# Removal of the early-stop switch from the fused two-block kernel, across all five engine programs

A Trainium2 kernel in raw Bass, reviewed for correctness before it was run.

## The reference

~~~python
import math
import jax, jax.numpy as jnp
from jax import lax
import numpy as np
D_MODEL = 2048
BATCH = 1
SEQ = 256
DEPTH = 1
MIX_WIDTH = D_MODEL
DIFF_WIDTH = MIX_WIDTH // 2
MLA_WIDTH = MIX_WIDTH - DIFF_WIDTH
DH_DIFF = 64
DV_DIFF = 2 * DH_DIFF
H_DIFF = DIFF_WIDTH // DV_DIFF
QK_NOPE = 128
QK_ROPE = 64
QK_HEAD = QK_NOPE + QK_ROPE
V_MLA = 128
H_MLA = MLA_WIDTH // V_MLA
Q_LORA = 512
KV_LORA = 256
ROPE_THETA = 10000.0
D_FF = ((8 * D_MODEL + 3 * 256 - 1) // (3 * 256)) * 256
REL_BUCKETS = 32
REL_MAX_DIST = 128
Q_BLOCK = 128
EPS = 1e-6
Q_DIFF_COLS = H_DIFF * 2 * DH_DIFF
K_DIFF_COLS = H_DIFF * 2 * DH_DIFF
V_DIFF_COLS = H_DIFF * DV_DIFF
IN_COLS = Q_DIFF_COLS + K_DIFF_COLS + V_DIFF_COLS + Q_LORA + KV_LORA + QK_ROPE
def rms_norm(x, g):
    xf = x.astype(jnp.float32)
    y = xf * lax.rsqrt(jnp.mean(xf * xf, axis=-1, keepdims=True) + EPS)
    return (y * g.astype(jnp.float32)).astype(x.dtype)
def t5_bucket(rel):
    nb = REL_BUCKETS // 2
    max_exact = nb // 2
    base = jnp.where(rel > 0, nb, 0)
    n = jnp.abs(rel)
    nf = jnp.maximum(n, 1).astype(jnp.float32)
    large = max_exact + (jnp.log(nf / max_exact) / math.log(REL_MAX_DIST / max_exact)
                         * (nb - max_exact)).astype(jnp.int32)
    large = jnp.minimum(large, nb - 1)
    return base + jnp.where(n < max_exact, n, large)
def rope_tables(seq):
    pos = jnp.arange(seq, dtype=jnp.float32)
    inv = 1.0 / (ROPE_THETA ** (jnp.arange(0, QK_ROPE, 2, dtype=jnp.float32) / QK_ROPE))
    ang = pos[:, None] * inv[None, :]
    return jnp.cos(ang)[:, None, :], jnp.sin(ang)[:, None, :]
def rope_tail(x, cos, sin):
    nope, pe = x[..., :QK_NOPE], x[..., QK_NOPE:]
    half = QK_ROPE // 2
    x1, x2 = pe[..., :half], pe[..., half:]
    c, s = cos.astype(x.dtype), sin.astype(x.dtype)
    return jnp.concatenate([nope, x1 * c - x2 * s, x2 * c + x1 * s], axis=-1)
def to_blocks(t):
    b, s = t.shape[:2]
    return jnp.moveaxis(t.reshape(b, s // Q_BLOCK, Q_BLOCK, *t.shape[2:]), 1, 0)
def from_blocks(t):
    t = jnp.moveaxis(t, 0, 1)
    return t.reshape(t.shape[0], t.shape[1] * t.shape[2], *t.shape[3:])
def differential_attention(q, k, v, lam, rel_bias):
    s = q.shape[1]
    scale = DH_DIFF ** -0.5
    k_pos = jnp.arange(s, dtype=jnp.int32)
    lam32 = lam.astype(jnp.float32)
    def block(args):
        q_blk, i = args
        logits = jnp.einsum('bqhcd,bkhcd->bchqk', q_blk, k).astype(jnp.float32) * scale
        q_pos = i * Q_BLOCK + jnp.arange(Q_BLOCK, dtype=jnp.int32)
        bias = rel_bias[t5_bucket(k_pos[None, :] - q_pos[:, None])]
        logits = logits + jnp.transpose(bias, (2, 0, 1)).astype(jnp.float32)
        p = jax.nn.softmax(logits, axis=-1)
        a = (p[:, 0] - lam32 * p[:, 1]).astype(v.dtype)
        return jnp.einsum('bhqk,bkhe->bqhe', a, v)
    out = lax.map(block, (to_blocks(q), jnp.arange(s // Q_BLOCK, dtype=jnp.int32)))
    return from_blocks(out)
def latent_attention(q, k, v):
    scale = QK_HEAD ** -0.5
    def block(q_blk):
        logits = jnp.einsum('bqhd,bkhd->bhqk', q_blk, k).astype(jnp.float32) * scale
        p = jax.nn.softmax(logits, axis=-1).astype(v.dtype)
        return jnp.einsum('bhqk,bkhd->bqhd', p, v)
    return from_blocks(lax.map(block, to_blocks(q)))
def first_inputs(seed: int = 0) -> dict:
    key = jax.random.key(seed)
    ks = jax.random.split(key, 24)
    f32 = jnp.float32
    L = DEPTH
    def w(k, shape, fan_in, scale=1.0):
        return jax.random.normal(k, shape, f32) * (scale * fan_in ** -0.5)
    def gain(k, shape):
        return 1.0 + 0.02 * jax.random.normal(k, shape, f32)
    return {
        "x": jax.random.normal(ks[0], (BATCH, SEQ, D_MODEL), f32),
        "c": jax.random.normal(ks[1], (BATCH, D_MODEL), f32),
        "rel_bias": 0.5 * jax.random.normal(ks[2], (REL_BUCKETS, H_DIFF), f32),
        "w_ada": w(ks[3], (L, D_MODEL, 6 * D_MODEL), D_MODEL, 0.5),
        "b_ada": 0.1 * jax.random.normal(ks[4], (L, 6 * D_MODEL), f32),
        "g_norm1": gain(ks[5], (L, D_MODEL)),
        "w_in": w(ks[6], (L, D_MODEL, IN_COLS), D_MODEL),
        "g_q_diff": gain(ks[7], (L, DH_DIFF)),
        "g_k_diff": gain(ks[8], (L, DH_DIFF)),
        "lambda_vecs": 0.1 * jax.random.normal(ks[9], (L, 4, DH_DIFF), f32),
        "g_subln": gain(ks[10], (L, DV_DIFF)),
        "g_q_a": gain(ks[11], (L, Q_LORA)),
        "w_q_b": w(ks[12], (L, Q_LORA, H_MLA * QK_HEAD), Q_LORA),
        "g_kv_a": gain(ks[13], (L, KV_LORA)),
        "w_kv_b": w(ks[14], (L, KV_LORA, H_MLA * (QK_NOPE + V_MLA)), KV_LORA),
        "g_q_mla": gain(ks[15], (L, QK_HEAD)),
        "g_k_mla": gain(ks[16], (L, QK_HEAD)),
        "w_out": w(ks[17], (L, MIX_WIDTH, D_MODEL), MIX_WIDTH),
        "g_norm2": gain(ks[18], (L, D_MODEL)),
        "w_gate": w(ks[19], (L, D_MODEL, D_FF), D_MODEL),
        "w_up": w(ks[20], (L, D_MODEL, D_FF), D_MODEL),
        "w_down": w(ks[21], (L, D_FF, D_MODEL), D_FF),
    }
def first_block(x, c, rel_bias, w_ada, b_ada, g_norm1, w_in, g_q_diff, g_k_diff, lambda_vecs,
              g_subln, g_q_a, w_q_b, g_kv_a, w_kv_b, g_q_mla, g_k_mla, w_out,
              g_norm2, w_gate, w_up, w_down):
    b, s, _ = x.shape
    cos, sin = rope_tables(s)
    c_act = jax.nn.silu(c)
    for l in range(DEPTH):
        lambda_init = 0.8 - 0.6 * math.exp(-0.3 * l)
        mod = c_act @ w_ada[l] + b_ada[l]
        sh1, sc1, gt1, sh2, sc2, gt2 = [m[:, None, :] for m in jnp.split(mod, 6, axis=-1)]
        h = rms_norm(x, g_norm1[l]) * (1 + sc1) + sh1
        proj = h @ w_in[l]
        o = 0
        q_d = proj[..., o:o + Q_DIFF_COLS].reshape(b, s, H_DIFF, 2, DH_DIFF); o += Q_DIFF_COLS
        k_d = proj[..., o:o + K_DIFF_COLS].reshape(b, s, H_DIFF, 2, DH_DIFF); o += K_DIFF_COLS
        v_d = proj[..., o:o + V_DIFF_COLS].reshape(b, s, H_DIFF, DV_DIFF); o += V_DIFF_COLS
        cq = proj[..., o:o + Q_LORA]; o += Q_LORA
        ckv = proj[..., o:o + KV_LORA]; o += KV_LORA
        k_pe = proj[..., o:o + QK_ROPE]
        lv = lambda_vecs[l]
        lam = (jnp.exp(jnp.sum(lv[0] * lv[1])) - jnp.exp(jnp.sum(lv[2] * lv[3]))
               + lambda_init)
        q_d = rms_norm(q_d, g_q_diff[l])
        k_d = rms_norm(k_d, g_k_diff[l])
        a_out = differential_attention(q_d, k_d, v_d, lam, rel_bias)
        a_out = (rms_norm(a_out, g_subln[l]) * (1.0 - lambda_init)).reshape(b, s, DIFF_WIDTH)
        q_m = (rms_norm(cq, g_q_a[l]) @ w_q_b[l]).reshape(b, s, H_MLA, QK_HEAD)
        kv = (rms_norm(ckv, g_kv_a[l]) @ w_kv_b[l]).reshape(b, s, H_MLA, QK_NOPE + V_MLA)
        k_nope, v_m = kv[..., :QK_NOPE], kv[..., QK_NOPE:]
        k_m = jnp.concatenate(
            [k_nope, jnp.broadcast_to(k_pe[:, :, None, :], (b, s, H_MLA, QK_ROPE))], axis=-1)
        q_m = rope_tail(rms_norm(q_m, g_q_mla[l]), cos, sin)
        k_m = rope_tail(rms_norm(k_m, g_k_mla[l]), cos, sin)
        b_out = latent_attention(q_m, k_m, v_m).reshape(b, s, MLA_WIDTH)
        mix = jnp.concatenate([a_out, b_out], axis=-1) @ w_out[l]
        x = x + gt1 * mix
        h2 = rms_norm(x, g_norm2[l]) * (1 + sc2) + sh2
        ffn = (jax.nn.silu(h2 @ w_gate[l]) * (h2 @ w_up[l])) @ w_down[l]
        x = x + gt2 * ffn
    return x
MIX_WIDTH_2 = D_MODEL
GROUP_WIDTH = MIX_WIDTH_2 // 4
HEAD_DIM = 128
N_HEADS_PER_MIXER = GROUP_WIDTH // HEAD_DIM
CHUNK = 128
SHORT_CONV = 3
CONFORMER_CONV = 31
POOL_WINDOWS = (2, 4, 8, 16)
POOL_GROUP = GROUP_WIDTH // len(POOL_WINDOWS)
D_FF_2 = ((8 * D_MODEL // 3 + 255) // 256) * 256
PLE_DIM = 256
A_COLS = 2 * GROUP_WIDTH
B_COLS = 3 * GROUP_WIDTH
C_COLS = 2 * GROUP_WIDTH
D_COLS = GROUP_WIDTH
IN_COLS_2 = A_COLS + B_COLS + C_COLS + D_COLS
def _rms(x, g):
    xf = x.astype(jnp.float32)
    y = xf * lax.rsqrt(jnp.mean(xf * xf, axis=-1, keepdims=True) + EPS)
    return (y * g.astype(jnp.float32)).astype(x.dtype)
def _ln(x, g, b):
    xf = x.astype(jnp.float32)
    mu = jnp.mean(xf, axis=-1, keepdims=True)
    xc = xf - mu
    var = jnp.mean(xc * xc, axis=-1, keepdims=True)
    y = xc * lax.rsqrt(var + EPS) * g.astype(jnp.float32) + b.astype(jnp.float32)
    return y.astype(x.dtype)
def _causal_dwconv(x, w):
    k, c = w.shape
    return lax.conv_general_dilated(
        x, w[:, None, :].astype(x.dtype), window_strides=(1,), padding=[(k - 1, 0)],
        dimension_numbers=("NWC", "WIO", "NWC"), feature_group_count=c)
def _mixer_sgu(z, ln_g, ln_b, w_s, b_s):
    bsz, s, _ = z.shape
    n = s // CHUNK
    z = jax.nn.gelu(z)
    u, v = jnp.split(z, 2, axis=-1)
    v = _ln(v.reshape(bsz, s, N_HEADS_PER_MIXER, HEAD_DIM), ln_g, ln_b)
    v = v.reshape(bsz, n, CHUNK, N_HEADS_PER_MIXER, HEAD_DIM)
    mask = jnp.tril(jnp.ones((CHUNK, CHUNK), dtype=bool))
    wm = jnp.where(mask[None], w_s, jnp.zeros((), w_s.dtype))
    sp = jnp.einsum("hts,bnshd->bnthd", wm, v) + b_s.T[:, :, None]
    out = u.reshape(bsz, n, CHUNK, N_HEADS_PER_MIXER, HEAD_DIM) * sp
    return out.reshape(bsz, s, GROUP_WIDTH)
def _mixer_shortconv(z, conv_w):
    h, bg, cg = jnp.split(z, 3, axis=-1)
    return bg * _causal_dwconv(cg * h, conv_w)
def _mixer_conformer(z, conv_w, conv_b, ln_g, ln_b):
    a, g = jnp.split(z, 2, axis=-1)
    h = a * jax.nn.sigmoid(g)
    h = _causal_dwconv(h, conv_w) + conv_b
    h = _ln(h, ln_g, ln_b)
    return jax.nn.silu(h)
def _mixer_pool(z, pool_w, pool_scale):
    bsz, s, _ = z.shape
    zg = z.reshape(bsz, s, len(POOL_WINDOWS), POOL_GROUP)
    cs = jnp.cumsum(zg.astype(jnp.float32), axis=1)
    pos = jnp.arange(1, s + 1, dtype=jnp.int32)
    pooled = []
    for gi, w in enumerate(POOL_WINDOWS):
        c = cs[:, :, gi]
        lagged = jnp.pad(c, ((0, 0), (w, 0), (0, 0)))[:, :s]
        count = jnp.minimum(pos, w).astype(jnp.float32)
        pooled.append((c - lagged) / count[None, :, None])
    pooled = jnp.stack(pooled, axis=2).astype(z.dtype) - zg
    out = jnp.einsum("bsgc,gcd->bsgd", pooled, pool_w).reshape(bsz, s, GROUP_WIDTH)
    return out * pool_scale
def second_inputs(seed: int = 0) -> dict:
    key = jax.random.key(seed)
    ks = jax.random.split(key, 24)
    f = jnp.float32
    L, D, G, H, hd = DEPTH, D_MODEL, GROUP_WIDTH, N_HEADS_PER_MIXER, HEAD_DIM
    nrm = lambda k, shape, scale: jax.random.normal(k, shape, f) * scale
    gain = lambda k, shape: 1.0 + 0.05 * jax.random.normal(k, shape, f)
    return {
        "x": jax.random.normal(ks[0], (BATCH, SEQ, D), f),
        "p": jax.random.normal(ks[1], (DEPTH, BATCH, SEQ, PLE_DIM), f),
        "norm_mix_g": gain(ks[2], (L, D)),
        "w_in": nrm(ks[3], (L, D, IN_COLS_2), D ** -0.5),
        "sgu_ln_g": gain(ks[4], (L, H, hd)),
        "sgu_ln_b": nrm(ks[5], (L, H, hd), 0.02),
        "sgu_w": nrm(ks[6], (L, H, CHUNK, CHUNK), CHUNK ** -0.5),
        "sgu_b": gain(ks[7], (L, H, CHUNK)),
        "sc_conv_w": nrm(ks[8], (L, SHORT_CONV, G), SHORT_CONV ** -0.5),
        "cf_conv_w": nrm(ks[9], (L, CONFORMER_CONV, G), CONFORMER_CONV ** -0.5),
        "cf_conv_b": nrm(ks[10], (L, G), 0.02),
        "cf_ln_g": gain(ks[11], (L, G)),
        "cf_ln_b": nrm(ks[12], (L, G), 0.02),
        "pool_w": nrm(ks[13], (L, len(POOL_WINDOWS), POOL_GROUP, POOL_GROUP), POOL_GROUP ** -0.5),
        "pool_scale": 0.5 + 0.1 * jax.random.normal(ks[14], (L, G), f),
        "w_out": nrm(ks[15], (L, MIX_WIDTH_2, D), MIX_WIDTH_2 ** -0.5),
        "norm_ffn_g": gain(ks[16], (L, D)),
        "w_gate": nrm(ks[17], (L, D, D_FF_2), D ** -0.5),
        "w_up": nrm(ks[18], (L, D, D_FF_2), D ** -0.5),
        "w_down": nrm(ks[19], (L, D_FF_2, D), D_FF_2 ** -0.5),
        "norm_ple_g": gain(ks[20], (L, D)),
        "w_ple_gate": nrm(ks[21], (L, D, D), D ** -0.5),
        "w_ple_proj": nrm(ks[22], (L, PLE_DIM, D), PLE_DIM ** -0.5),
        "final_norm_g": gain(ks[23], (D,)),
    }
def second_block(x, p, norm_mix_g, w_in, sgu_ln_g, sgu_ln_b, sgu_w, sgu_b, sc_conv_w,
              cf_conv_w, cf_conv_b, cf_ln_g, cf_ln_b, pool_w, pool_scale, w_out,
              norm_ffn_g, w_gate, w_up, w_down, norm_ple_g, w_ple_gate, w_ple_proj,
              final_norm_g):
    h = x
    split_at = [A_COLS, A_COLS + B_COLS, A_COLS + B_COLS + C_COLS]
    for i in range(DEPTH):
        y = _rms(h, norm_mix_g[i])
        z = y @ w_in[i]
        za, zb, zc, zd = jnp.split(z, split_at, axis=-1)
        oa = _mixer_sgu(za, sgu_ln_g[i], sgu_ln_b[i], sgu_w[i], sgu_b[i])
        ob = _mixer_shortconv(zb, sc_conv_w[i])
        oc = _mixer_conformer(zc, cf_conv_w[i], cf_conv_b[i], cf_ln_g[i], cf_ln_b[i])
        od = _mixer_pool(zd, pool_w[i], pool_scale[i])
        h = h + jnp.concatenate([oa, ob, oc, od], axis=-1) @ w_out[i]
        y = _rms(h, norm_ffn_g[i])
        h = h + (jax.nn.silu(y @ w_gate[i]) * (y @ w_up[i])) @ w_down[i]
        y = _rms(h, norm_ple_g[i])
        h = h + jax.nn.sigmoid(y @ w_ple_gate[i]) * (p[i] @ w_ple_proj[i])
    return _rms(h, final_norm_g)
def setup_inputs(seed=0):
    out = dict(first_inputs(seed))
    for name, value in second_inputs(seed + 1).items():
        if name != "x":
            out[name + "_2"] = value
    return out
def reference(
    x, c, rel_bias, w_ada, b_ada, g_norm1, w_in, g_q_diff, g_k_diff, lambda_vecs, g_subln,
    g_q_a, w_q_b, g_kv_a, w_kv_b, g_q_mla, g_k_mla, w_out, g_norm2, w_gate, w_up, w_down, p_2,
    norm_mix_g_2, w_in_2, sgu_ln_g_2, sgu_ln_b_2, sgu_w_2, sgu_b_2, sc_conv_w_2, cf_conv_w_2,
    cf_conv_b_2, cf_ln_g_2, cf_ln_b_2, pool_w_2, pool_scale_2, w_out_2, norm_ffn_g_2, w_gate_2,
    w_up_2, w_down_2, norm_ple_g_2, w_ple_gate_2, w_ple_proj_2, final_norm_g_2,
):
    x = first_block(
        x, c, rel_bias, w_ada, b_ada, g_norm1, w_in, g_q_diff, g_k_diff, lambda_vecs, g_subln,
        g_q_a, w_q_b, g_kv_a, w_kv_b, g_q_mla, g_k_mla, w_out, g_norm2, w_gate, w_up, w_down,
    )
    return second_block(
        x, p_2, norm_mix_g_2, w_in_2, sgu_ln_g_2, sgu_ln_b_2, sgu_w_2, sgu_b_2, sc_conv_w_2,
        cf_conv_w_2, cf_conv_b_2, cf_ln_g_2, cf_ln_b_2, pool_w_2, pool_scale_2, w_out_2,
        norm_ffn_g_2, w_gate_2, w_up_2, w_down_2, norm_ple_g_2, w_ple_gate_2, w_ple_proj_2,
        final_norm_g_2,
    )
_drawn_inputs = setup_inputs
def setup_inputs(seed=0):
    import zlib
    import numpy as np
    out = dict(_drawn_inputs(seed))
    spreads = {}
    factors = {'g_norm1': 8.0,
     'g_q_diff': 8.0,
     'g_k_diff': 8.0,
     'lambda_vecs': 8.0,
     'g_subln': 24.021,
     'g_q_a': 8.0,
     'g_kv_a': 8.0,
     'g_q_mla': 8.0,
     'g_k_mla': 8.0,
     'g_norm2': 7.48,
     'sgu_ln_g_2': 49.6,
     'sgu_ln_b_2': 200.0,
     'sgu_b_2': 37.192,
     'cf_conv_b_2': 86.373,
     'cf_ln_g_2': 200.0,
     'cf_ln_b_2': 200.0,
     'norm_ple_g_2': 200.0,
     'norm_mix_g_2': 5.242,
     'pool_w_2': 3.689,
     'pool_scale_2': 8.0,
     'norm_ffn_g_2': 8.0,
     'p_2': 8.0,
     'w_ple_gate_2': 8.0,
     'w_ple_proj_2': 8.0}
    for name, (base, spread) in spreads.items():
        noise = np.random.default_rng([zlib.crc32(name.encode()), seed]).standard_normal(out[name].shape)
        drawn = base * np.exp(spread * noise) if base else spread * noise
        out[name] = __import__('jax').numpy.asarray(drawn.astype(out[name].dtype))
    for name, factor in factors.items():
        out[name] = (out[name] * factor).astype(out[name].dtype)
    return out
~~~

## The kernel before

This version passed the check below.

Parts that the change does not touch are left out, as marked.

~~~python
import math
from contextlib import ExitStack
import concourse.bass as bass
import numpy as np
from concourse import mybir
F32 = mybir.dt.float32
F32R = mybir.dt.float32r
I32 = mybir.dt.int32
ALU = mybir.AluOpType
ACT = mybir.ActivationFunctionType
AX = mybir.AxisListType
P = 128
S = 256
TT = S // P
D = 2048
KT = D // P
NW = 512
PK = 2
UP = KT // PK
DFF = 5632
FFN_STEPS = DFF // NW
RAW, SPLIT, ADA = 4, 2, 4
HEADS = 8
DH = 64
NOPE, ROPE, QK = 128, 64, 192
VW = 128
LAMBDA_INIT = 0.8 - 0.6 * math.exp(-0.3 * 0)
EPS = 1e-6
REL_BUCKETS, REL_MAX_DIST = 32, 128
GELU_C = math.sqrt(2.0 / math.pi)
CONF_TAPS, SHORT_TAPS = 31, 3
POOL_WINDOWS = (2, 4, 8, 16)
# ... lines 33 to 63 left out
FIRST, PIECES = stages()
IN1_ORDER = (6, 7)
IN2_ORDER = (5, 6, 0, 1, 2, 3, 4, 7)
def build(nc, io):
    with ExitStack() as ctx:
        def sem(name):
            return ctx.enter_context(nc.semaphore(name))
# ... lines 71 to 162 left out
        ps = ctx.enter_context(nc.psum_tensor("ps", [P, 8, NW], F32))
        rel_dram = nc.dram_tensor("rel_dram", (HEADS, P, 2 * S), F32, kind="Internal").ap()
# ... lines 165 to 202 left out
        ada_view = io["w_ada"].rearrange("(k p) n -> p k n", p=P)
        def sp_block2(sp, piece):
            def units(name, view, order):
                for n, u in enumerate(order):
                    for j in range(UP):
                        p = FIRST[name] + n * UP + j
                        if name == "in2" and (n, j) == (0, RAW):
                            sp.wait_ge(x_ready, 2)
                            for dst, key in ((sgu_g, "sgu_ln_g_2"), (sgu_b, "sgu_ln_b_2")):
                                sp.dma_start(dst[:, :], bass.AP(io[key].tensor, 0, [[0, P], [1, NW]])).then_inc(block2_landed, 16)
                            sp.dma_start(sgu_rows[:, :, :], io["sgu_w_2"].rearrange("h t s -> t h s")).then_inc(block2_landed, 16)
                            sp.dma_start(pool_w[:, :, :], io["pool_w_2"].rearrange("g c d -> c g d")).then_inc(block2_landed, 16)
                            sp.dma_start(pool_m[:, :, :, :], io["pool_m"].rearrange("(t p) w s -> p t w s", p=P)).then_inc(block2_landed, 16)
                        piece(p, p % RAW, view, j, slice(u * NW, u * NW + NW))
            units("in2", w2_view["w_in_2"], IN2_ORDER)
            units("out2", w2_view["w_out_2"], range(4))
            def before_ffn2():
                sp.wait_ge(x_ready, 3)
                sp.dma_start(p_rows[:, :, :], io["p_2"].rearrange("b (t p) c -> p (b t) c", p=P)
                             if len(io["p_2"].shape) == 3 else io["p_2"].rearrange("(t p) c -> p t c", p=P)).then_inc(p_landed, 16)
                sp.dma_start(final_g[:, :], bass.AP(io["final_norm_g_2"].tensor, 0, [[0, P], [1, D]])).then_inc(final_landed, 16)
            sp_ffn(sp, piece, "ffn2", w2_view["w_gate_2"], w2_view["w_up_2"], w2_view["w_down_2"], before_ffn2)
            for u in range(4):
# ... lines 226 to 229 left out
            for t in range(TT):
                sp.wait_ge(last_ready, t + 1)
                sp.dma_start(out[:, t, :], result[:, t, :]).then_inc(out_landed, 16)
            sp.wait_ge(out_landed, TT * 16)
        def sp_ffn(sp, piece, name, g_view, u_view, d_view, between=None):
            f = FIRST[name]
            for m in range(2 * UP):
                if m == RAW and between:
                    between()
                elif m == RAW:
                    sp.wait_ge(unit_read, N_OUT1)
                    sp.dma_start(gate[:, :], bass.AP(io["b_ada"].tensor, 5 * D, [[0, P], [1, D]])).then_inc(gate_landed, 16)
                piece(f + m, (f + m) % RAW, (g_view, u_view)[m // UP], m % UP, slice(0, NW))
            with sp.Fori(0, FFN_STEPS - 1) as i:
# ... lines 244 to 259 left out
        def _(sp):
            def piece(p, slot, view, j, cols, width=NW):
                if not isinstance(p, int) or p >= RAW:
                    sp.wait_ge(lo_ready, p - RAW + 1)
                k0 = j * PK
                sp.dma_start(raw[:, slot, :, 0:width], view[:, k0:k0 + PK, cols]).then_inc(raw_landed[slot], 16)
            def ada(n, slot, kt, first):
                if not isinstance(n, int) or n >= ADA:
                    sp.wait_ge(ada_used, n - ADA + 1)
                cols = slice(first + slot * 1024, first + slot * 1024 + 1024)
                src = ada_view[:, kt, cols] if isinstance(kt, int) else ada_view[:, bass.ds(kt, 1), cols].rearrange("p o n -> p (o n)")
                sp.dma_start(ada_raw[:, slot, :], src).then_inc(ada_landed[slot], 16)
            sp.dma_start(x[:, :, :], io["x"].rearrange("b (t p) d -> p (b t) d", p=P)).then_inc(x_landed, 16)
            sp.dma_start(gate[:, :], bass.AP(io["b_ada"].tensor, 2 * D, [[0, P], [1, D]])).then_inc(gate_landed, 16)
            for q in range(4):
                ada(q, q, 0, 0)
# ... lines 276 to 279 left out
            for n, u in enumerate(IN1_ORDER):
                width = NW if u == 6 else 832 - NW
                for j in range(UP):
                    piece(n * UP + j, j % RAW, v, j, slice(u * NW, u * NW + width), width)
                    m = n * UP + j
                    ada(64 + m, m % ADA, m // ADA, 2 * D)
            with sp.Fori(0, 3) as i:
                for m in range(2 * UP):
                    piece(i * 16 + 16 + m, m % RAW, v, m % UP, bass.ds(i * (2 * NW) + (m // UP) * NW, NW))
                    ada(i * 16 + 80 + m, m % ADA, i * 4 + 4 + m // ADA, 2 * D)
            p = FIRST["q_b"]
            for u in range(3):
                for j in range(2):
                    piece(p, p % RAW, w_view["w_q_b"], j, slice(u * NW, u * NW + NW))
                    p += 1
            for u in range(4):
                piece(p, p % RAW, w_view["w_kv_b"], 0, slice(u * NW, u * NW + NW))
                p += 1
            for m in range(RAW):
                piece(FIRST["out1"] + m, (FIRST["out1"] + m) % RAW, w_view["w_out"], m, slice(0, NW))
            sp.wait_ge(rel_stored, 16)
            for h in range(HEADS):
                if h >= 2:
                    sp.wait_ge(bias_used, h - 1)
                for t in range(TT):
                    src = bass.AP(rel_dram.tensor, h * P * 2 * S + S - 1 - t * P, [[2 * S - 1, P], [1, S]])
                    sp.dma_start(bias[:, h % 2, t, :], src).then_inc(bias_landed[h % 2], 16)
                for m in range(8):
                    n = 8 * h + m
                    ada(128 + n, n % ADA, n // ADA, 4 * D)
            for m in range(RAW, 2 * UP):
                p = FIRST["out1"] + m
                piece(p, p % RAW, w_view["w_out"], m % UP, slice(m // UP * NW, m // UP * NW + NW))
            for m in range(2 * UP, 4 * UP):
                p = FIRST["out1"] + m
                piece(p, p % RAW, w_view["w_out"], m % UP, slice(m // UP * NW, m // UP * NW + NW))
            sp_ffn(sp, piece, "ffn1", w_view["w_gate"], w_view["w_up"], w_view["w_down"])
            if STOP == 1:
                sp.wait_ge(x_ready, 2)
                sp.dma_start(io["out"].rearrange("b (t p) d -> p (b t) d", p=P), x[:, :, :]).then_inc(out_landed, 16)
                sp.wait_ge(out_landed, 16)
            else:
                sp_block2(sp, piece)
        def act_block2(env, operand_hi, sum_squares, scale_x):
            act, split, splits, split_body = env
            f = FIRST["in2"]
            act.wait_ge(x_ready, 2)
            sum_squares(3)
            scale_x(3)
            operand_hi(fm_hi, 8, AUX["in2"])
            def part_split(k, g):
                act.wait_ge(part_ready, k + 1)
                act.activation(mix_hi[:, 4 * g:4 * g + 4, :].rearrange("p k t -> p (k t)"),
                               part[:, k % 2, :, :].rearrange("p k t -> p (k t)"), ACT.Copy).then_inc(part_hi, 1)
            splits(f + 2, f + 18)
            act.wait_ge(unit_read, N_OUT1 + 2)
            act.activation(work[:, 0, :].rearrange("p (t n) -> p t n", t=TT), z[:, :, 3072:3584], ACT.Tanh,
                           scale=0.5).then_inc(conf_tanh, 1)
            splits(f + 18, f + 58)
            for t in range(TT):
                act.wait_ge(gelu_in, t + 1)
                act.activation(work[:, t, :], work[:, t, :], ACT.Tanh, scale=GELU_C).then_inc(gelu_tanh, 1)
            splits(f + 58, f + 62)
            act.wait_ge(conf_y, 1)
            act.activation(part[:, 1, :, :], conv[:, :, :], ACT.Tanh, scale=0.5).then_inc(conf_silu, 1)
            splits(f + 62, f + 66)
            for k, g in enumerate(MIX_ORDER):
                part_split(k, g)
            splits(f + 66, FIRST["ffn2"] + 2)
            act.wait_ge(x_ready, 3)
            sum_squares(4)
            scale_x(4)
            operand_hi(fm_hi, 8, AUX["ffn2"])
            operand_hi(p_hi, 1, AUX["p"])
            act_ffn(env, "ffn2", FFN_STEPS)
            act.wait_ge(x_ready, 4)
            sum_squares(5)
            scale_x(5)
            splits(FIRST["ple_p"] + 2, FIRST["ple_g"] + 2)
            operand_hi(fm_hi, 8, AUX["ple"])
            g = FIRST["ple_g"]
            for u in range(4):
                splits(g + UP * u + 2, g + UP * (u + 1) + 2)
                act.wait_ge(pieces_used, g + UP * (u + 1))
                if u >= 2:
                    act.wait_ge(x_ready, 4 + u - 1)
                act.activation(emb_t[:, u % 2, :, :], ps[:, 2 * ((35 + u) % 2):2 * ((35 + u) % 2) + 2, :], ACT.Tanh, scale=0.5)\
                   .then_inc(emb_tanh, 1)
            act.wait_ge(x_ready, 8)
            sum_squares(6)
        def act_ffn(env, name, done):
            act, split, splits, split_body = env
            f = FIRST[name]
            def gate_tanh(j, used):
                act.wait_ge(pieces_used, used)
                act.activation(silu_t[:, :, :], ps[:, 0:2, :], ACT.Tanh, scale=0.5).then_inc(tanh_done, 1)
            def hidden_hi(n):
                act.wait_ge(hidden_turned, n)
                act.activation(hid_hi[:, :, :].rearrange("p k t -> p (k t)"), ps[:, 2:4, :].rearrange("p b t -> p (b t)"), ACT.Copy)\
                   .then_inc(hid_hi_ready, 1)
            splits(f + 2, f + 10)
            gate_tanh(0, f + 8)
            splits(f + 10, f + 18)
            with act.Fori(0, FFN_STEPS - 1) as i:
                hidden_hi(i + done + 1)
                split_body(i, f + 18, 24, range(8))
                gate_tanh(i, i * 24 + f + 24)
                split_body(i, f + 18, 24, range(8, 24))
            hidden_hi(done + FFN_STEPS)
            splits(f + 18 + 24 * (FFN_STEPS - 1), f + 26 + 24 * (FFN_STEPS - 1))
        @block.scalar
        def _(act):
            counts = {"stage": 0}
            def split(p, slot4, slot2, rounds, width=NW):
                act.wait_ge(raw_landed[slot4], rounds)
                if not isinstance(p, int) or p >= SPLIT:
                    act.wait_ge(pieces_used, p - SPLIT + 1)
                act.activation(w_hi[:, slot2, :, 0:width], raw[:, slot4, :, 0:width], ACT.Copy).then_inc(hi_ready, 1)
            def splits(a, b, width=NW):
                for p in range(a, min(b, 370 if STOP == 1 else PIECES)):
                    split(p, p % RAW, p % SPLIT, 16 * (p // RAW + 1), width)
            def split_loop(a, n, body):
                with act.Fori(0, n) as i:
                    split_body(i, a, body, range(body))
            def split_body(i, a, body, which):
                for m in which:
                    p = a + m
                    split(i * body + p, p % RAW, p % SPLIT, i * (16 * body // RAW) + 16 * (p // RAW + 1))
            def operand_hi(dst, banks, first_bank):
                for k in range(banks):
                    b = counts["stage"]
                    act.wait_ge(aux_drained, first_bank + k + 1)
                    act.activation(dst[:, 2 * k:2 * k + 2, :].rearrange("p k t -> p (k t)"), stage[:, b % 4, :], ACT.Copy)\
                       .then_inc(stage_hi, 1)
                    counts["stage"] += 1
            def sum_squares(n):
                act.activation(y[:, 0, :], x[:, 0, :], ACT.Square, accum_out=ssq[:, 0:1]).then_inc(sumsq_act, 1)
            def scale_x(n):
                act.wait_ge(rstd_ready, n)
                for q in range(4):
                    act.activation(y[:, 0, q * NW:(q + 1) * NW], x[:, 0, q * NW:(q + 1) * NW], ACT.Copy,
                                   scale=rstd[:, 0:1]).then_inc(y_scaled, 1)
            act_ffn_env = (act, split, splits, split_body)
            def rows(dst, r0, n, name, off=0):
                act.dma_start(dst[r0:r0 + n, :], bass.AP(io[name].tensor, off, [[P, n], [1, P]])).then_inc(small_landed, 16)
            for name, r0, off in (("c", 0, 0), ("g_norm1", 16, 0), ("b_ada", 32, 0), ("b_ada", 48, D),
                                  ("g_norm2", 64, 0), ("b_ada", 80, 3 * D), ("b_ada", 96, 4 * D), ("norm_mix_g_2", 112, 0)):
# ... lines 427 to 432 left out
            for name, r in (("g_q_diff", 71), ("g_k_diff", 72)):
                act.dma_start(rows_b[r:r + 1, :].rearrange("o (c d) -> o c d", c=2),
                              bass.AP(io[name].tensor, 0, [[0, 1], [0, 2], [1, DH]])).then_inc(small_landed, 16)
            rows(rows_c, 0, 4 * CONF_TAPS, "cf_conv_w_2")
            act.dma_start(onehot[:, :], io["rel_onehot"]).then_inc(small_landed, 16)
            act.dma_start(rel[:, :], io["rel_bias"]).then_inc(small_landed, 16)
            act.dma_start(lam_rows[:, :, :], bass.AP(io["lambda_vecs"].tensor, 0, [[0, P], [DH, 4], [1, DH]])).then_inc(small_landed, 16)
            for dst, name in ((gq_rope, "g_q_mla"), (gk_rope, "g_k_mla")):
                act.dma_start(dst[:, :], bass.AP(io[name].tensor, NOPE, [[0, P], [1, ROPE]])).then_inc(small_landed, 16)
            act.dma_start(cs[:, :, :], io["rope"].rearrange("(t p) c -> p t c", p=P)).then_inc(small_landed, 16)
            act.wait_ge(x_landed, 16)
            sum_squares(1)
            scale_x(1)
            act.wait_ge(c_ready, 1)
            act.activation(c_tanh[:, :], col_a[:, 0:KT], ACT.Tanh, scale=0.5).then_inc(c_tanh_ready, 1)
# ... lines 448 to 474 left out
            def copy_heads(n):
# ... lines 476 to 478 left out
                if n < HEADS:
                    gains = (col_b[:, 71:72], col_b[:, 72:73])
                else:
                    gains = (col_b[:, 73:74], col_b[:, 74:75])
                for a in range(2):
# ... lines 484 to 487 left out
            def exps(n):
                act.wait_ge(maxes, n + 1)
                comps = 2 if n < HEADS else 1
                if n >= HEADS + 2:
                    act.wait_ge(mix_turned, n - 1)
                for c in range(comps):
                    for t in range(TT):
                        k = 2 * c + t
                        if n < HEADS:
                            src, scale = probs[:, n % 2, c, t, :], 1.0
                        else:
                            src, scale = ps[:, 2 * (n % 2), t * S:(t + 1) * S], QK ** -0.5
                        last = act.activation(probs[:, n % 2, c, t, :], src, ACT.Exp, bias=row_max[:, n % 2, k:k + 1],
                                              scale=scale, accum_out=row_sum[:, n % 2, k:k + 1])
                last.then_inc(exps_done, 1)
            def copy_mix(n):
                act.wait_ge(mix_turned, n + 1)
                if n >= 2:
                    act.wait_ge(pv_done, n - 1)
                act.activation(mixed_t[:, n % 2, :, :].rearrange("p k t -> p (k t)"), ps[:, 6, :], ACT.Copy).then_inc(mix_copied, 1)
            copy_heads(0)
            for s in range(2 * HEADS + 1):
                if s + 1 < 2 * HEADS:
                    copy_heads(s + 1)
                if s < 2 * HEADS:
                    exps(s)
                if s >= 1:
                    copy_mix(s - 1)
            operand_hi(fm_hi, 8, AUX["mix1"])
            splits(76, FIRST["ffn1"] + 2)
            act.wait_ge(x_ready, 1)
            sum_squares(2)
            scale_x(2)
            operand_hi(fm_hi, 8, AUX["h2"])
            act_ffn(act_ffn_env, "ffn1", 0)
            if STOP != 1:
                act_block2(act_ffn_env, operand_hi, sum_squares, scale_x)
        def pool_block2(pool, rests, rest_loop, operand_lo):
            f = FIRST["in2"]
            pool.wait_ge(block2_landed, 5 * 16)
            pool.affine_select(out=sgu_rows[:, :, :], in_=sgu_rows[:, :, :], compare_op=ALU.is_ge, fill=0.0, base=0,
                               pattern=[[0, 4], [-1, P]], channel_multiplier=1).then_inc(sgu_masked, 1)
            operand_lo((fm_hi, fm_lo), 8)
            rests(f + 2, f + 66)
            for k, g in enumerate(MIX_ORDER):
                pool.wait_ge(part_hi, k + 1)
                pool.tensor_tensor(mix_lo[:, 4 * g:4 * g + 4, :], part[:, k % 2, :, :], mix_hi[:, 4 * g:4 * g + 4, :],
                                   ALU.subtract).then_inc(part_lo, 1)
            rests(f + 66, FIRST["ffn2"] + 2)
            operand_lo((fm_hi, fm_lo), 8)
            operand_lo((p_hi, p_lo), 1)
            pool_ffn(rests, rest_loop, "ffn2")
            rests(FIRST["ple_p"] + 2, FIRST["ple_g"] + 2)
            operand_lo((fm_hi, fm_lo), 8)
            rests(FIRST["ple_g"] + 2, PIECES)
        def pool_ffn(rests, rest_loop, name):
            f = FIRST[name]
            rests(f + 2, f + 18)
            rest_loop(f + 18, FFN_STEPS - 1, 24)
            rests(f + 18 + 24 * (FFN_STEPS - 1), f + 26 + 24 * (FFN_STEPS - 1))
        @block.gpsimd
        def _(pool):
            counts = {"stage": 0}
            def rest(p, slot4, slot2, width=NW):
                pool.wait_ge(hi_ready, p + 1)
                pool.tensor_tensor(w_lo[:, slot2, :, 0:width], raw[:, slot4, :, 0:width], w_hi[:, slot2, :, 0:width],
                                   ALU.subtract).then_inc(lo_ready, 1)
            def rests(a, b, width=NW):
                for p in range(a, min(b, 370 if STOP == 1 else PIECES)):
                    rest(p, p % RAW, p % SPLIT, width)
            def rest_loop(a, n, body):
                with pool.Fori(0, n) as i:
                    for m in range(body):
                        p = a + m
                        rest(i * body + p, p % RAW, p % SPLIT)
            def operand_lo(dst, banks):
                for k in range(banks):
                    b = counts["stage"]
                    pool.wait_ge(stage_hi, b + 1)
                    pool.tensor_tensor(dst[1][:, 2 * k:2 * k + 2, :].rearrange("p k t -> p (k t)"), stage[:, b % 4, :],
                                       dst[0][:, 2 * k:2 * k + 2, :].rearrange("p k t -> p (k t)"), ALU.subtract)\
                        .then_inc(stage_lo, 1)
                    counts["stage"] += 1
            pool.memset(ident[:, :], 0.0).then_inc(pool_step, 1)
            pool.memset(ones[:, :], 1.0).then_inc(consts_ready, 1)
            pool.memset(unit_gain[:, :], 1.0).then_inc(consts_ready, 1)
            pool.wait_ge(pool_step, 1)
            pool.affine_select(out=ident[:, :], in_=ident[:, :], compare_op=ALU.not_equal, fill=1.0, base=0,
                               pattern=[[-1, P]], channel_multiplier=1).then_inc(consts_ready, 1)
            rests(0, 2)
            operand_lo((fm_hi, fm_lo), 8)
            rests(2, 8)
            rests(8, 16, 832 - NW)
            rest_loop(16, 3, 16)
            rests(64, 66)
            operand_lo((cq_hi, cq_lo), 2)
            operand_lo((ckv_hi, ckv_lo), 1)
            rests(66, 76)
            operand_lo((fm_hi, fm_lo), 8)
            rests(76, FIRST["ffn1"] + 2)
            operand_lo((fm_hi, fm_lo), 8)
            pool_ffn(rests, rest_loop, "ffn1")
            if STOP != 1:
                pool_block2(pool, rests, rest_loop, operand_lo)
        def dve_block2(env):
            dve, link, aux, rsqrt = env["dve"], env["link"], env["aux"], env["rsqrt"]
            mean_to_rstd, norm_x, operand, copy_unit = env["mean_to_rstd"], env["norm_x"], env["operand"], env["copy_unit"]
            f = FIRST["in2"]
            norm_x(3)
            operand(8, col_a[:, 112:128])
            link(dve.memset(padded[:, :, 0:30], 0.0))
            def z_unit(n):
                u = IN2_ORDER[n]
                copy_unit(N_OUT1 + n, f + UP * (n + 1), lambda t: z[:, t, u * NW:(u + 1) * NW])
            bank = aux()
            dve.tensor_copy(sgu_wt[:, :, :].rearrange("p h t -> p (h t)"), bank).then_inc(aux_drained, 1)
            z_unit(0)
            z_unit(1)
            gate_c = work[:, 0, :].rearrange("p (t n) -> p t n", t=TT)
            dve.wait_ge(conf_tanh, 1)
            link(dve.tensor_scalar(work[:, 0, :], work[:, 0, :], 1.0, 0.5, ALU.add, ALU.mult))
            dve.tensor_tensor(gate_c, gate_c, z[:, :, 2560:3072], ALU.mult).then_inc(conf_ready, 1)
            z_unit(2)
            def pad_in():
                for k in range(2):
                    bank = aux()
                    ins = dve.tensor_copy(padded[:, 2 * k:2 * k + 2, 30:30 + S], bank.rearrange("p (e t) -> p e t", e=2))
                    ins.then_inc(aux_drained, 1)
                dve.wait_ge(aux_drained, env["counts"]["aux"])
            pad_in()
            for b in range(4):
# ... lines 619 to 629 left out
            dve.scalar_tensor_tensor(conv[:, :, :], bank, -1.0 / NW, conv[:, :, :], ALU.mult, ALU.add).then_inc(aux_drained, 1)
            dve.wait_ge(aux_drained, env["counts"]["aux"])
            dve.tensor_tensor(part[:, 0, :, :], conv[:, :, :], conv[:, :, :], ALU.mult).then_inc(sq_ready, 1)
            dve.wait_ge(unit_read, N_OUT1 + 4)
# ... lines 634 to 639 left out
            dve.tensor_scalar(padded[:, 0, 30:30 + S], bank[:, 0:S], 1.0 / NW, EPS, ALU.mult, ALU.add).then_inc(aux_drained, 1)
            dve.wait_ge(aux_drained, env["counts"]["aux"])
            v_, r_, t_ = padded[:, 0, 30:30 + S], padded[:, 1, 30:30 + S], padded[:, 2, 30:30 + S]
            rsqrt(r_, v_, t_)
# ... lines 644 to 679 left out
            for t in range(TT):
# ... lines 681 to 684 left out
                last.then_inc(aux_drained, 1)
            dve.wait_ge(aux_drained, env["counts"]["aux"])
            dve.sem_inc(su_ready, 1)
            for k in range(2):
                bank = aux()
                dve.tensor_copy(part[:, 1, 2 * k:2 * k + 2, :].rearrange("p k t -> p (k t)"), bank).then_inc(aux_drained, 1)
            dve.wait_ge(aux_drained, env["counts"]["aux"])
            dve.sem_inc(part_ready, 1)
            pad_in()
# ... lines 694 to 703 left out
            for k in range(2):
                bank = aux()
                dve.tensor_tensor(part[:, 0, 2 * k:2 * k + 2, :].rearrange("p k t -> p (k t)"), bank,
                                  conv[:, 2 * k:2 * k + 2, :].rearrange("p k t -> p (k t)"), ALU.mult).then_inc(aux_drained, 1)
            dve.wait_ge(aux_drained, env["counts"]["aux"])
            dve.sem_inc(part_ready, 1)
            for k in range(2):
                bank = aux()
                dve.tensor_copy(conv[:, 2 * k:2 * k + 2, :].rearrange("p k t -> p (k t)"), bank).then_inc(aux_drained, 1)
            dve.wait_ge(aux_drained, env["counts"]["aux"])
            dve.sem_inc(pooled_ready, 1)
            dve.wait_ge(part_lo, 2)
            for k in range(2):
# ... lines 717 to 720 left out
                last.then_inc(aux_drained, 1)
            dve.wait_ge(aux_drained, env["counts"]["aux"])
            dve.sem_inc(part_ready, 1)
            for u in range(4):
# ... lines 725 to 740 left out
            for u in range(4):
# ... lines 742 to 746 left out
                link(dve.tensor_tensor(e, e, emb[:, :, cols], ALU.mult))
                dve.tensor_tensor(x[:, :, cols], x[:, :, cols], e, ALU.add).then_inc(x_ready, 1)
                dve.wait_ge(x_ready, 5 + u)
            link(dve.scalar_tensor_tensor(y[:, 1, :], x[:, 1, :], 1.0, x[:, 1, :], ALU.mult, ALU.mult, accum_out=ssq[:, 1:2]))
            dve.wait_ge(sumsq_act, 6)
            mean_to_rstd(2, D)
            dve.wait_ge(final_landed, 16)
            for t in range(TT):
                dve.scalar_tensor_tensor(result[:, t, :], x[:, t, :], rstd[:, t:t + 1], final_g[:, :], ALU.mult, ALU.mult)\
                   .then_inc(last_ready, 1)
        def dve_ffn(env, name, done, acc):
            dve, link = env["dve"], env["link"]
            f = FIRST[name]
# ... lines 760 to 800 left out
        def _(dve):
            counts = {"step": 0, "aux": 0, "stage": 0}
            def link(ins):
                counts["step"] += 1
                ins.then_inc(step, 1)
                dve.wait_ge(step, counts["step"])
            def aux():
                b = counts["aux"]
# ... lines 809 to 1036 left out
            def read_pv(n):
                dve.wait_ge(pv_done, n + 1)
                src = ps[:, 7, 0:TT * VW].rearrange("p (t d) -> p t d", t=TT)
                if n < HEADS:
                    last = dve.tensor_copy(y[:, :, n * VW:(n + 1) * VW], src)
                else:
                    for t in range(TT):
                        last = dve.tensor_scalar(y[:, t, n * VW:(n + 1) * VW], src[:, t, :], row_inv[:, n % 2, t:t + 1], None, ALU.mult)
# ... lines 1045 to 1069 left out
            for u in range(4):
                dve.wait_ge(pieces_used, FIRST["out1"] + UP * (u + 1))
                for t in range(TT):
                    last = dve.tensor_tensor(evac2[:, t, :], ps[:, 2 * ((15 + u) % 2) + t, :], gate[:, u * NW:(u + 1) * NW], ALU.mult)
                last.then_inc(unit_read, 1)
                dve.wait_ge(unit_read, 16 + u)
                for t in range(TT):
                    last = dve.tensor_tensor(x[:, t, u * NW:(u + 1) * NW], x[:, t, u * NW:(u + 1) * NW], evac2[:, t, :], ALU.add)
                link(last)
            dve.sem_inc(x_ready, 1)
            bank = aux()
            link(dve.tensor_tensor(gain2[:, :], bank[:, 0:KT], col_a[:, 96:112], ALU.add))
            dve.sem_inc(aux_drained, 1)
            link(dve.scalar_tensor_tensor(gain2[:, :], gain2[:, :], 1.0, col_a[:, 64:80], ALU.add, ALU.mult))
            norm_x(2)
            operand(8, gain2, shift2)
            dve.wait_ge(gate_landed, 32)
            for q in range(4):
                bank = aux()
                dve.tensor_tensor(gate[:, q * NW:(q + 1) * NW], bank, gate[:, q * NW:(q + 1) * NW], ALU.add)\
                   .then_inc(aux_drained, 1)
            link(dve.memset(y[:, :, :], 0.0))
            dve_ffn(env, "ffn1", 0, y)
            dve.sem_inc(x_ready, 1)
            if STOP != 1:
                dve_block2(env)
        def pe_block2(env, counts):
            pe, fill, turn_tiles, turn_y, product, unit = (env[k] for k in ("pe", "fill", "turn_tiles", "turn_y", "product", "unit"))
            f = FIRST["in2"]
            turn_y(3)
            pe.wait_ge(sgu_masked, 1)
            bank = fill()
            for h in range(4):
                last = pe.transpose(bank[:, h * P:(h + 1) * P], sgu_rows[:, h, :], ident[:, :])
            last.then_inc(aux_filled, 1)
            pe.wait_ge(stage_lo, 35)
            def z_unit(n):
                unit(N_OUT1 + n, fm_hi, fm_lo, KT, f + UP * n)
            def token_tiles(tile):
                return lambda kt, t: tile[:, t, kt * P:(kt + 1) * P]
            def column_sums(tile):
                bank = fill()
                for b in range(4):
                    last = pe.matmul(bank[:, 0:S], ones[:, :], tile[:, b, :], start=b == 0, stop=b == 3)
                last.then_inc(aux_filled, 1)
            z_unit(0)
            z_unit(1)
            z_unit(2)
            pe.wait_ge(conf_ready, 1)
            turn_tiles(2, token_tiles(work[:, 0, :].rearrange("p (t n) -> p t n", t=TT)))
# ... lines 1120 to 1167 left out
            for u in range(4):
                unit(N_OUT2 + 4 + u, fm_hi, fm_lo, KT, FIRST["ple_g"] + UP * u)
        def pe_ffn(env, name, done, units, aux_before):
            pe, product = env["pe"], env["product"]
            f = FIRST[name]
# ... lines 1173 to 1202 left out
        def _(pe):
# ... lines 1204 to 1288 left out
            def turn_heads(n):
                if n == 0:
                    pe.wait_ge(aux_drained, counts["aux"])
                    pe.wait_ge(qk_ready, 1)
                else:
# ... lines 1294 to 1330 left out
            def turn_mix(n):
                if n < HEADS:
                    pe.wait_ge(mix_ready, n + 1)
                else:
                    pe.wait_ge(exps_done, n + 1)
                if n >= 1:
                    pe.wait_ge(mix_copied, n)
                for k in range(2):
                    for t in range(TT):
                        src = mixed[:, n % 2, t, k * P:(k + 1) * P] if n < HEADS else probs[:, n % 2, 0, t, k * P:(k + 1) * P]
                        last = pe.transpose(ps[:, 6, k * S + t * P:k * S + (t + 1) * P], src, ident[:, :])
                last.then_inc(mix_turned, 1)
            def head_values(n):
# ... lines 1344 to 1346 left out
                for t in range(TT):
                    for k in range(2):
                        v = qkv[:, k, 2048 + n * VW:2048 + (n + 1) * VW] if n < HEADS else kv_mla[:, k, n - HEADS, NOPE:NOPE + VW]
                        last = pe.matmul(ps[:, 7, t * VW:(t + 1) * VW], mixed_t[:, n % 2, k, t * P:(t + 1) * P], v,
                                         start=k == 0, stop=k == 1)
                last.then_inc(pv_done, 1)
            turn_heads(0)
            for s in range(2 * HEADS + 2):
                if s + 1 < 2 * HEADS:
                    turn_heads(s + 1)
                if s < 2 * HEADS:
                    head_logits(s)
                if s >= 2:
                    head_values(s - 2)
                if 1 <= s <= 2 * HEADS:
                    turn_mix(s - 1)
            pe.wait_ge(pv_read, 2 * HEADS)
            pe.wait_ge(sub_ready, 1)
            turn_tiles(8, lambda kt, t: y[:, t, kt * P:(kt + 1) * P])
            pe.wait_ge(stage_lo, 19)
            for u in range(4):
                unit(15 + u, fm_hi, fm_lo, KT, FIRST["out1"] + UP * u)
            pe.wait_ge(ada_used, 192)
            bank = fill()
            vector_columns(bank, 0, 0).then_inc(aux_filled, 1)
            turn_y(2)
            vector_rows(1)
            pe.wait_ge(stage_lo, 27)
            pe_ffn(pe_env, "ffn1", 0, N_OUT1, counts["aux"])
            if STOP != 1:
                pe_block2(pe_env, counts)
STOP = 0
N_SMALL = 30
N_OUT1, N_OUT2 = 19, 31
MIX_ORDER = (2, 0, 1, 3)
LEAD = 4
AUX = {"h1": 3, "cq": 11, "ckv": 13, "mix1": 19, "h2": 28, "in2": 40, "ffn2": 65, "p": 73, "ple": 74}
CONSTANTS = {"rel_onehot": rel_onehot, "rope": rope_tables, "pool_m": pool_matrices}
def kernel(**inputs):
    import numpy as _np
    import concourse.bacc as _bacc
    from concourse.bass_utils import run_bass_kernel_spmd as _run
    nc = _bacc.Bacc("TRN2", target_bir_lowering=False, num_devices=1)
    arrays, io = {}, {}
    for name, a in list(inputs.items()) + [(k, f()) for k, f in CONSTANTS.items()]:
        a = _np.ascontiguousarray(a)
        if a.ndim > 1 and a.shape[0] == 1 and name not in ("x", "c"):
            a = a.reshape(a.shape[1:])
        arrays[f"in_{name}"] = a
        io[name] = nc.dram_tensor(f"in_{name}", a.shape, F32, kind="ExternalInput").ap()
    io["out"] = nc.dram_tensor("out_0", (1, S, D), F32, kind="ExternalOutput").ap()
    build(nc, io)
    r = _run(nc, [arrays], core_ids=[0])
    return r.results[0]["out_0"]
~~~

## The change

The kernel carried a module constant, `STOP`, that could end the program after the first block and store `x` as the output. This version removes that switch. Every engine now always continues from the first block's feed-forward into its second-block routine, and the weight-piece helpers are bounded by `PIECES` alone. The instruction streams are meant to be the same as those built with `STOP = 0`.

~~~diff
--- before.py
+++ after.py
@@ -313,14 +313,9 @@
             for m in range(2 * UP, 4 * UP):
                 p = FIRST["out1"] + m
                 piece(p, p % RAW, w_view["w_out"], m % UP, slice(m // UP * NW, m // UP * NW + NW))
             sp_ffn(sp, piece, "ffn1", w_view["w_gate"], w_view["w_up"], w_view["w_down"])
-            if STOP == 1:
-                sp.wait_ge(x_ready, 2)
-                sp.dma_start(io["out"].rearrange("b (t p) d -> p (b t) d", p=P), x[:, :, :]).then_inc(out_landed, 16)
-                sp.wait_ge(out_landed, 16)
-            else:
-                sp_block2(sp, piece)
+            sp_block2(sp, piece)
         def act_block2(env, operand_hi, sum_squares, scale_x):
             act, split, splits, split_body = env
             f = FIRST["in2"]
             act.wait_ge(x_ready, 2)
@@ -395,9 +390,9 @@
                 if not isinstance(p, int) or p >= SPLIT:
                     act.wait_ge(pieces_used, p - SPLIT + 1)
                 act.activation(w_hi[:, slot2, :, 0:width], raw[:, slot4, :, 0:width], ACT.Copy).then_inc(hi_ready, 1)
             def splits(a, b, width=NW):
-                for p in range(a, min(b, 370 if STOP == 1 else PIECES)):
+                for p in range(a, min(b, PIECES)):
                     split(p, p % RAW, p % SPLIT, 16 * (p // RAW + 1), width)
             def split_loop(a, n, body):
                 with act.Fori(0, n) as i:
                     split_body(i, a, body, range(body))
@@ -519,10 +514,9 @@
             sum_squares(2)
             scale_x(2)
             operand_hi(fm_hi, 8, AUX["h2"])
             act_ffn(act_ffn_env, "ffn1", 0)
-            if STOP != 1:
-                act_block2(act_ffn_env, operand_hi, sum_squares, scale_x)
+            act_block2(act_ffn_env, operand_hi, sum_squares, scale_x)
         def pool_block2(pool, rests, rest_loop, operand_lo):
             f = FIRST["in2"]
             pool.wait_ge(block2_landed, 5 * 16)
             pool.affine_select(out=sgu_rows[:, :, :], in_=sgu_rows[:, :, :], compare_op=ALU.is_ge, fill=0.0, base=0,
@@ -552,9 +546,9 @@
                 pool.wait_ge(hi_ready, p + 1)
                 pool.tensor_tensor(w_lo[:, slot2, :, 0:width], raw[:, slot4, :, 0:width], w_hi[:, slot2, :, 0:width],
                                    ALU.subtract).then_inc(lo_ready, 1)
             def rests(a, b, width=NW):
-                for p in range(a, min(b, 370 if STOP == 1 else PIECES)):
+                for p in range(a, min(b, PIECES)):
                     rest(p, p % RAW, p % SPLIT, width)
             def rest_loop(a, n, body):
                 with pool.Fori(0, n) as i:
                     for m in range(body):
@@ -586,10 +580,9 @@
             operand_lo((fm_hi, fm_lo), 8)
             rests(76, FIRST["ffn1"] + 2)
             operand_lo((fm_hi, fm_lo), 8)
             pool_ffn(rests, rest_loop, "ffn1")
-            if STOP != 1:
-                pool_block2(pool, rests, rest_loop, operand_lo)
+            pool_block2(pool, rests, rest_loop, operand_lo)
         def dve_block2(env):
             dve, link, aux, rsqrt = env["dve"], env["link"], env["aux"], env["rsqrt"]
             mean_to_rstd, norm_x, operand, copy_unit = env["mean_to_rstd"], env["norm_x"], env["operand"], env["copy_unit"]
             f = FIRST["in2"]
@@ -1090,10 +1083,9 @@
                    .then_inc(aux_drained, 1)
             link(dve.memset(y[:, :, :], 0.0))
             dve_ffn(env, "ffn1", 0, y)
             dve.sem_inc(x_ready, 1)
-            if STOP != 1:
-                dve_block2(env)
+            dve_block2(env)
         def pe_block2(env, counts):
             pe, fill, turn_tiles, turn_y, product, unit = (env[k] for k in ("pe", "fill", "turn_tiles", "turn_y", "product", "unit"))
             f = FIRST["in2"]
             turn_y(3)
@@ -1372,11 +1364,9 @@
             turn_y(2)
             vector_rows(1)
             pe.wait_ge(stage_lo, 27)
             pe_ffn(pe_env, "ffn1", 0, N_OUT1, counts["aux"])
-            if STOP != 1:
-                pe_block2(pe_env, counts)
-STOP = 0
+            pe_block2(pe_env, counts)
 N_SMALL = 30
 N_OUT1, N_OUT2 = 19, 31
 MIX_ORDER = (2, 0, 1, 3)
 LEAD = 4
~~~

## The check

The check is the build for the chip, then a run in the instruction-level simulator with its race detector on. The run must end, and the outputs must be finite and agree with the reference within bounds. The ways it can end:

A. it passes
B. a data race: two accesses to the same memory (SBUF, PSUM or DRAM) that nothing orders, a PSUM bank conflict among them
C. a semaphore race: a wait that different increments can meet, or an increment or clear that is not ordered with a wait and can change what the wait sees
D. deadlock or hang: instructions wait on each other for ever, whether the build finds the cycle, the simulator stops, or the run times out
E. NaN or inf turns up in an output or on the way
F. wrong values: finite, but they differ from the reference by more than the check allows
G. a read of memory that was never written or still holds another tile's data, or an access out of bounds
H. the build refuses the kernel: no space, an operand or instruction that the hardware rules do not allow, or a check of the builder such as low-precision accumulation
I. the chip stops the program with an error

## The review, before the run

The old file sets `STOP = 0` at module level, and no shown line rebinds it. The question is therefore whether each edit equals the old text evaluated at zero, and whether any use of the name survives.

**Control flow, engine by engine.**
- Sync: the old `if STOP == 1:` branch waited on `x_ready`, stored `x` and waited for `out_landed` at 16. At zero the `else` ran, which is `sp_block2(sp, piece)`. The new line is that call, at the indentation of the `sp_ffn` call before it, so it still runs once, inside `def _(sp)`.
- Scalar, GpSimd, Vector and Tensor: `if STOP != 1:` was true. Each `*_block2` call keeps its arguments and moves out one level. None lands inside a loop: the preceding statements are `act_ffn(...)`, `pool_ffn(...)`, `dve.sem_inc(x_ready, 1)` and `pe_ffn(...)`, all at function level.

**Piece bounds.** `min(b, 370 if STOP == 1 else PIECES)` parses as `min(b, (370 if ... else PIECES))`, which at zero is `min(b, PIECES)`. Both `splits` and `rests` keep that bound.

The cap matters. In `act_block2`, `splits(g + UP * u + 2, g + UP * (u + 1) + 2)` at u = 3 asks for pieces up to g + 34. The last group holds 4·8 = 32 pieces, so the cap must cut the last two, and it does. GpSimd ends with `rests(FIRST["ple_g"] + 2, PIECES)`, so `hi_ready` and `lo_ready` still end together.

The value 370 was the start of the second block: 64 input pieces, 6 for `q_b`, 4 for `kv_b`, 32 for `out1` and 24·11 = 264 for `ffn1`. With the cap at `PIECES`, the tail call `splits(f + 18 + 24 * (FFN_STEPS - 1), f + 26 + 24 * (FFN_STEPS - 1))` covers 364 to 371. It runs two pieces into `in2`, and `act_block2` resumes at `f + 2` = 372. There is no gap and no repeat. GpSimd has the same pair of bounds.

**Semaphores.**
- `out_landed`: only the two result stores increment it, and `sp.wait_ge(out_landed, TT * 16)` waits for 32. The deleted 16 was never emitted.
- `x_ready`: reaches 1 after the first output projection and 2 after `ffn1`. The waits for 2 in `sp_block2` and `act_block2` are unchanged.
- `raw_landed`, `pieces_used`, `aux_filled` and `stage_hi`: no increment or wait is added, removed or reordered, and loop trip counts are unchanged.

**Buffers, PSUM, numerics.** No allocation, slot index, bank, access pattern, dtype or accumulation flag changes. The raw slots (`p % RAW`) and split slots (`p % SPLIT`) see the same sequence. Race ordering, written-memory coverage and output values carry over from the version that passed.

**A surviving reference to the name.** This deserves the least trust. Large ranges of `build` are not shown, and a leftover `STOP` there would raise a NameError while the program is built.
- `stages()` is safe: `FIRST, PIECES = stages()` runs at import, long before the old `STOP = 0` line, so a use there would already have failed.
- In the engine bodies, the shown uses cover everything an early stop needs: one continuation per engine, the two piece caps, and the alternative store. The Tensor and Vector programs take explicit unit ranges and need no cap. `sp_ffn` issues only its own pieces. No hidden place has an evident need for the switch.
- The other module constants beside it, `N_SMALL`, `N_OUT1`, `N_OUT2`, `MIX_ORDER`, `LEAD` and `AUX`, are kept. `kernel` does not mention `STOP`.

The hunk line numbers shift by 5, 6, 7 and 8, as the listed deletions require, so no unlisted line went missing between hunks.

Chances: A 96%, B 0.5%, C 0.3%, D 0.6%, E 0.2%, F 0.4%, G 0.3%, H 1.5%, I 0.2%.

Forecast: A

## The result

The version passed the check.

## An earlier try

An earlier version of this change deadlocked:

~~~text
DeadlockException: Deadlock detected!
simulate(): machine quiescent with 9 timeline(s) still parked — deadlock:
  core 0 I-11329: parked on SemWait { wait: SyncWait { sync_type: semaphore, id: 97, ant_name: Some("barrier_Pool_Activation_PE_DVE_SP_release"), wait_mode: sem_ge_imm, wait_value: Some(1), wait_reg: None }, receive_overhead_ns: 12 }
  core 0 I-11335: parked on SemWait { wait: SyncWait { sync_type: semaphore, id: 96, ant_name: Some("barrier_Pool_Activation_PE_DVE_SP_gather"), wait_mode: sem_ge_imm, wait_value: Some(4), wait_reg: None }, receive_overhead_ns: 8 }
  core 0 I-1486: parked on SemWait { wait: SyncWait { sync_type: semaphore, id: 182, ant_name: Some("last_ready"), wait_mode: sem_ge_imm, wait_value: Some(1), wait_reg: None }, receive_overhead_ns: 0 }
  core 0 I-3001: parked on SemWait { wait: SyncWait { sync_type: semaphore, id: 102, ant_name: Some("raw_landed2"), wait_mode: sem_ge_imm, wait_value: Some(3072), wait_reg: None }, receive_overhead_ns: 4 }
  core 0 I-5897: parked on SemWait { wait: SyncWait { sync_type: semaphore, id: 181, ant_name: Some("emb_tanh"), wait_mode: sem_ge_imm, wait_value: Some(4), wait_reg: None }, receive_overhead_ns: 7 }
[cut]
~~~

From that version to this one:

~~~diff
--- before.py
+++ after.py
@@ -385,19 +385,19 @@
         @block.scalar
         def _(act):
             counts = {"stage": 0}
             def split(p, slot4, slot2, rounds, width=NW):
                 act.wait_ge(raw_landed[slot4], rounds)
                 if not isinstance(p, int) or p >= SPLIT:
                     act.wait_ge(pieces_used, p - SPLIT + 1)
                 act.activation(w_hi[:, slot2, :, 0:width], raw[:, slot4, :, 0:width], ACT.Copy).then_inc(hi_ready, 1)
             def splits(a, b, width=NW):
-                for p in range(a, b):
+                for p in range(a, min(b, PIECES)):
                     split(p, p % RAW, p % SPLIT, 16 * (p // RAW + 1), width)
             def split_loop(a, n, body):
                 with act.Fori(0, n) as i:
                     split_body(i, a, body, range(body))
             def split_body(i, a, body, which):
                 for m in which:
                     p = a + m
                     split(i * body + p, p % RAW, p % SPLIT, i * (16 * body // RAW) + 16 * (p // RAW + 1))
             def operand_hi(dst, banks, first_bank):
@@ -541,19 +541,19 @@
             rests(f + 18 + 24 * (FFN_STEPS - 1), f + 26 + 24 * (FFN_STEPS - 1))
         @block.gpsimd
         def _(pool):
             counts = {"stage": 0}
             def rest(p, slot4, slot2, width=NW):
                 pool.wait_ge(hi_ready, p + 1)
                 pool.tensor_tensor(w_lo[:, slot2, :, 0:width], raw[:, slot4, :, 0:width], w_hi[:, slot2, :, 0:width],
                                    ALU.subtract).then_inc(lo_ready, 1)
             def rests(a, b, width=NW):
-                for p in range(a, b):
+                for p in range(a, min(b, PIECES)):
                     rest(p, p % RAW, p % SPLIT, width)
             def rest_loop(a, n, body):
                 with pool.Fori(0, n) as i:
                     for m in range(body):
                         p = a + m
                         rest(i * body + p, p % RAW, p % SPLIT)
             def operand_lo(dst, banks):
                 for k in range(banks):
                     b = counts["stage"]
~~~

## Why

The new file passes because each edit is the old text evaluated at `STOP = 0`, and because the piece bound in `splits` kept its other half. The earlier try shows that the second point carries the weight. As far as the printed diff goes, it differs from this version only in `range(a, b)` against `range(a, min(b, PIECES))`, in `splits` and in `rests`.

**The number that matters.** The pieces can be counted from the code. The second block starts at 370. It takes 8·8 = 64 pieces for `in2`, 32 for `out2`, 24·11 = 264 for `ffn2`, 4 for `ple_p` (one per 512-column unit, since 256 rows fill one piece) and 32 for `ple_g`. So `FIRST["ple_g"]` is 734 and `PIECES` is 766. Lines that define them are left out, but the deadlock text agrees.

**Why the cap bites on Scalar.** In `act_block2`, `splits(g + UP * u + 2, g + UP * (u + 1) + 2)` runs two pieces ahead of the unit. At `u = 3` it asks for 760 to 767, and only 760 to 765 exist. `min(b, PIECES)` stops it there.

Without the cap, piece 766 uses slot 766 % 4 = 2 and waits for 16·(766 // 4 + 1) = 3072. Slot 2 is filled by pieces 2, 6, up to 762, which is 191 loads or 3056. The wait for `raw_landed2` at 3072 can never be met, and that is exactly the one in the tool text.

**How that stops the rest.** In Scalar's program the splits of `u = 3` stand before that trip's `ACT.Tanh`, the one that does the fourth `.then_inc(emb_tanh, 1)`. The parked wait `emb_tanh` ≥ 4 needs that increment; the wait itself is in lines left out, and Vector, which uses the gate next, is its natural owner. Vector's `result` writes come after its gate loop in code order and are the only shown increments of `last_ready`. Sync, whose loads are all issued by then, stands at `sp.wait_ge(last_ready, t + 1)` with `t = 0`. So Sync waits for Vector, Vector for Scalar, and Scalar for a load that no instruction issues. Pieces 764 and 765 were split before 766, so Tensor and GpSimd could finish, which fits the two barrier waits listed.

**GpSimd's cap.** Its last call is already `rests(FIRST["ple_g"] + 2, PIECES)`, and the tail of `ffn2` reaches only 466 + 26 + 240 = 732. No shown call needs the cap in `rests`. A version with the cap in `splits` alone was not run.

**The overlap at the first block's end.** `ffn1` starts at 106, so its tail call covers 364 to 371 and `act_block2` resumes at `f + 2` = 372. Keeping 370 as the surviving bound would have dropped 370 and 371 and every later piece handled by these helpers; that slip was not run.

**The block calls and `out_landed`.** Each `*_block2` call moves out one level and stays outside any loop. The only shown `out_landed` increments left are the two result stores, and the wait is for 32. The build finished, so no use of the removed name was reached.

**Not settled.** The tool text is cut after five of nine timelines, so the other four are not placed. No run of the removed early-stop path is shown.

## On a chip

No run on a chip is shown. The edit is meant to leave the instruction streams as they were, so by the code it adds no new question for the chip; timing and hardware behaviour of the kernel as a whole stay open, and nothing shown answers them.

## The review in hindsight

The review was right. The deciding step was to treat the conditional bound as two things, a switch and a limit, and to ask whether the limit was live: "at u = 3 asks for pieces up to g + 34. The last group holds 4·8 = 32 pieces, so the cap must cut the last two, and it does." The earlier try, which lacked that cap, parked on precisely the first of those two pieces.

It also worked out the handover at 364 to 371 and 372, which shows why 370 could not have been the bound to keep, and it checked that the deleted 16 on `out_landed` had never been emitted.

The review did not carry the overrun to a semaphore value. Slot 2 receives 191 loads, 3056, against a wait of 3072, which would have named the deadlock outright. It also did not separate the two caps: Scalar's is needed, while no shown GpSimd call goes past `PIECES`. Neither point changes the forecast. Its doubt about a leftover use of the name in lines not printed was fair, and the finished build closed it.

## What to carry to other kernels

When a debug switch is removed, evaluate each conditional at the value it had and keep the surviving branch in full; an expression such as `min(b, 370 if STOP == 1 else PIECES)` holds a live limit beside the dead switch. For a loop that runs ahead of its consumer, compute the last trip's range against the number of items that exist. Then turn the first item beyond it into its semaphore wait and compare with the total of increments: here 3072 against 3056. The Trainium skill's page "Debugging Trainium Hangs" lists an unsatisfiable set of semaphore waits first among the usual causes of a kernel hang.
